# A change to a kernel

A Trainium2 kernel in raw Bass. Each change is traced through the code before it is run; then its result is given, and at the end why.

## The inputs

From the reference program:

~~~python
D_MODEL = 1024
BATCH = 1
SEQ = 256
DEPTH = 1
N_HEADS = 8
HEAD_DIM = D_MODEL // (2 * N_HEADS)
V_DIM = 2 * HEAD_DIM
ATT_QK_WIDTH = N_HEADS * 2 * HEAD_DIM
ATT_V_WIDTH = N_HEADS * V_DIM
ROPE_DIM = HEAD_DIM // 4
ROPE_THETA = 500000.0
Q_BLOCK = 128
POOL_WINDOWS = (2, 4, 8, 16)
N_POOL_GROUPS = 4
POOL_GROUP_IN = 128
POOL_WIDTH = N_POOL_GROUPS * POOL_GROUP_IN
POOL_GROUP_OUT = D_MODEL // N_POOL_GROUPS
N_BRANCHES = 2
D_FF = 4 * D_MODEL
IN_WIDTH = 2 * ATT_QK_WIDTH + ATT_V_WIDTH + POOL_WIDTH + N_BRANCHES * D_MODEL
RMS_EPS = 1e-6
MEM_LEN = 256
HEAD_DIM_2 = 64
NSA_HEADS = D_MODEL // 128
NSA_KV_HEADS = NSA_HEADS // 4
NSA_GROUP = NSA_HEADS // NSA_KV_HEADS
NSA_WIDTH = NSA_HEADS * HEAD_DIM_2
NSA_KV_WIDTH = NSA_KV_HEADS * HEAD_DIM_2
CMP_BLOCK = 32
CMP_STRIDE = 16
CMP_HIDDEN = 2 * HEAD_DIM_2
SLC_BLOCK = 64
N_SELECT = 8
WINDOW = 256
NSA_QBLOCK = SLC_BLOCK
GLA_HEADS = 4
GLA_DK = 64
GLA_DV = 128
GLA_KEY_WIDTH = GLA_HEADS * GLA_DK
GLA_GATE_RANK = 16
def setup_inputs(seed=0):
    out = dict(first_inputs(seed))
    for name, value in second_inputs(seed + 1).items():
        if name != "x":
            out[name + "_2"] = value
    return out
def setup_inputs(seed=0):
    import zlib
    import numpy as np
    out = dict(_drawn_inputs(seed))
    spreads = {}
    factors = {'lam_k1': 3.466,
     'lam_q2': 3.657,
     'subln_g': 5.096,
     'norm_mlp_g': 2.691,
     'ln_mix_g_2': 3.661,
     'nsa_gate_b_2': 5.892,
     'cmp_pos_k_2': 8.0,
     'gla_b_alpha_2': 3.26,
     'gla_norm_g_2': 8.0,
     'ln_x_g_2': 8.0,
     'ln_mem_g_2': 8.0,
     'ln_ffn_g_2': 13.692,
     'conv_b_2': 18.196,
     'ln_final_g_2': 7.948,
     'cmp_pos_v_2': 3.666}
    for name, (base, spread) in spreads.items():
        noise = np.random.default_rng([zlib.crc32(name.encode()), seed]).standard_normal(out[name].shape)
        drawn = base * np.exp(spread * noise) if base else spread * noise
        out[name] = __import__('jax').numpy.asarray(drawn.astype(out[name].dtype))
    for name, factor in factors.items():
        out[name] = (out[name] * factor).astype(out[name].dtype)
    return out
~~~

## The kernel

This version passes the check below. Parts that the changes do not touch are left out, as marked.

~~~python
import itertools
import math
from contextlib import ExitStack
import numpy as np
import concourse.bass as bass
from concourse import mybir
F32 = mybir.dt.float32
I32 = mybir.dt.int32
F32R = mybir.dt.float32r
ALU = mybir.AluOpType
ACT = mybir.ActivationFunctionType
AX = mybir.AxisListType.X
# ... lines 13 to 50 left out
def shape_constants():
    c = np.zeros((128, NCONST + NPOOL), np.float32)
# ... lines 53 to 58 left out
    put("cm", np.concatenate([np.zeros((128, 128)), np.where(causal, 0.0, -1e30)], 1))
# ... lines 60 to 62 left out
    end = np.arange(15) * 16 + 31
# ... lines 64 to 72 left out
    pool = np.zeros((128, 4, 3, 128), np.float64)
# ... lines 74 to 89 left out
    def wait_ge(self, sem, value):
        if value > self.seen.get(sem, 0):
            self.eng.wait_ge(sem, value)
            self.seen[sem] = value
class Own:
    def __init__(self, sem):
        self.sem, self.n = sem, 0
# ... lines 97 to 108 left out
        self.banks, self.after, self.full, self.read, self.eng = banks, after, full, read, eng
class Schedule:
    def __init__(self, A, full, read, s_unit):
        self.full, self.read, self.s_unit = full, read, s_unit
        self.steps, self.numbers, self.U = [], {}, {}
        self.last = [[] for _ in range(8)]
# ... lines 115 to 119 left out
        self.end = []
# ... lines 121 to 190 left out
        after = [w for b in banks for w in self.last[b]]
# ... lines 192 to 319 left out
    def weave(self, main, fill, ratio, until=None):
        acc = 0.0
        for _ in main:
# ... lines 323 to 328 left out
        for _ in fill:
            pass
    def weaved(self, main, fill, ratio):
        acc = 0.0
        for _ in main:
# ... lines 334 to 390 left out
        end = self.n_done + 4
# ... lines 392 to 412 left out
    def all(self, g):
        for _ in g:
# ... lines 415 to 437 left out
    def first_turns(self):
        for i in range(2):
            self.turn_ht(0, i, 0, "X", self.big)
            if i == 0:
                self.step("quarter_hi", k=0)
        for k in range(1, 4):
            self.step("quarter_hi", k=k)
        for i in range(2):
            self.step("quarter_lo", k=i)
            self.turn_lo(0, i, 0)
        for i in range(2):
            self.step("quarter_lo", k=2 + i)
# ... lines 450 to 461 left out
    def given(self, key, main):
        for _ in main:
# ... lines 464 to 471 left out
    def turns(self, key, name, g, bank, fill, lead=(1, 1)):
        for i in range(2):
            for _ in range(lead[i]):
# ... lines 475 to 478 left out
        for _ in fill:
# ... lines 480 to 525 left out
    def gates(self, g):
        for j in GATE_ORDER[2 * g:2 * g + 2]:
            for n, _ in enumerate(self.wide("gate", j, bank=self.gate)):
# ... lines 529 to 776 left out
    def run(self):
# ... lines 778 to 798 left out
        for _ in range(3):
# ... lines 800 to 802 left out
        for _ in range(3):
# ... lines 804 to 821 left out
        for _ in self.keys_and_queries():
# ... lines 823 to 826 left out
        for half in range(2):
            for i, _ in enumerate(self.wide("bn", half, K=4)):
# ... lines 829 to 869 left out
def two_blocks(nc, A, out):
    ctx = ExitStack()
    with ctx:
        def sb(name, *shape, dt=F32):
            return ctx.enter_context(nc.sbuf_tensor(name, list(shape), dt))
        def sem(name):
            return ctx.enter_context(nc.semaphore(name))
# ... lines 877 to 887 left out
        low = [both(f"low{i}", 128, UNIT) for i in range(NSLOT)]
        AR, ARr = both("AR", 128, 18432)
# ... lines 890 to 918 left out
        def ar(off, *shape):
            return part(AR, 18432, off, shape)
        def wk(off, *shape):
            return part(WK, 4096, off, shape)
        def ars(off, off2, *shape):
            return Split(part(ARr, 18432, off, shape), part(ARr, 18432, off2, shape), part(AR, 18432, off2, shape))
        def wks(off, off2, *shape):
            return Split(part(WKr, 4096, off, shape), part(WKr, 4096, off2, shape), part(WK, 4096, off2, shape))
        PS = ctx.enter_context(nc.psum_tensor("PS", [128, 8, 512], F32))
        def bank(use):
            return PS[:, use.banks[0], :]
# ... lines 930 to 932 left out
        GAIN = {0: G[0], 1: G[1], 2: G[2], 3: G[3]}
        G_MEM = G[4]
        CB = VC[:, 0, 48:70]
        BA = VC[:, 0, 70:72]
        POS = (VC[:, 0, 72:88], VC[:, 1, 66:82])
        CW = VC[:, 1, 0:66].rearrange("p (t c) -> p t c", t=3)
        Q = ar(0, 2, 1024)
        Kn = ar(2048, 2, 1024)
        QT = ar(4096, 8, 256)
        KT = ar(6144, 8, 256)
        V = ar(8192, 2, 1024)
        UP = ar(10240, 2, 512)
        DT = ar(11264, 4, 256)
        GT = ar(12288, 2, 2048)
        cs = ar(16384, 2, 4, 8)
        rt = ar(16448, 2, 2, 16, 8)
        pm = ar(2048, 4, 3, 128)
        AN = Q
        MG = Kn
        MT = ars(4096, 6144, 8, 256)
        ZT = ars(0, 8192, 32, 256)
        MEM = ar(16384, 2, 1024)
        MEMT = wks(0, 2048, 8, 256)
        lm = st[:, 16:32]
        nlam = lm[:, 4:5]
        QA = ar(0, 4, 256)
        KSW = ar(1024, 2, 256)
        VSW = ar(1536, 2, 2, 128)
        XC = ar(2048, 2, 256)
        XC2 = ar(5120, 2, 256)
        KCT = ar(4096, 2, 256)
        Z = ar(2560, 2, 16, 30)
        GN = ar(4000, 2, 24)
        AL = ar(3584, 256)
        QB = ar(4096, 2, 256)
        KB = ar(4608, 2, 256)
        EB = ar(5120, 2, 256)
        EN = ar(5632, 2, 256)
        EL = ar(6144, 2, 256)
        GAT = ar(6144, 256)
        VB = ar(6656, 2, 512)
        RB = ar(7680, 2, 512)
        MRG = ar(8704, 2, 2048)
        KX = ar(12800, 4, 256)
        VX = ar(13824, 2, 512)
        ONT = ars(2560, 14848, 4, 256)
        OGT = ars(15872, 16896, 4, 256)
        OG = XN[:].rearrange("p i n -> p (i n)")[:, 0:1024].rearrange("p (i n) -> p i n", i=2)
        QL = [part(ARr, 18432, at, (4, 512)) for at in (10752, 6656)]
        VN = XN[:, 0, 0:512].rearrange("p (b n) -> p b n", b=2)
        KC = ar(3840, 2, 15)
        VC2 = ar(3872, 2, 64)
        HC = ar(17920, 2, 30)
        HG, HY = ar(16896, 2, 128), ar(17152, 2, 128)
        Z2 = [ars(8704 + 480 * c, 2560 + 480 * c, 16, 30) for c in range(2)]
        AT = ar(17408, 4, 128)
        ALN = st[:, 96:128].rearrange("p (i n) -> p i n", i=2)
        SQ = [XN[:, 1, 512 * i:512 * i + 512].rearrange("p (h d) -> p h d", h=4) for i in range(2)]
        STATE = [None, EL[:, 0, :].rearrange("p (a e) -> p a e", a=2),
                 EL[:, 1, :].rearrange("p (a e) -> p a e", a=2),
                 XC[:, 0, :].rearrange("p (a e) -> p a e", a=2)]
        MX = ars(4096, 6144, 8, 256)
        QX = ar(0, 4, 256)
        OX = ars(1024, 2048, 4, 256)
        XRS = st[:, 114:116]
        FG = ar(15360, 1024)
        SQX = ar(16384, 2, 1024)
        UT = wk(3072, 2, 256)
        FT = ars(4096, 4096 + 5632, 22, 256)
        XG = ar(0, 2, 1024)
        cm = const("cm")
        dist = const("dist")
        cdist = const("cdist").rearrange("p (i n) -> p i n", i=2)
        cmask = const("cmask").rearrange("p (i n) -> p i n", i=2)
        SC = 128.0 ** -0.5
        full = [sem(f"full{b}") for b in range(8)]
        read = [sem(f"read{b}") for b in range(8)]
        loaded = [sem(f"loaded{i}") for i in range(NSLOT)]
        s_hi, s_lo, s_unit = sem("unit_hi"), sem("unit_lo"), sem("unit_end")
        own_act, own_dve, own_pool = sem("own_act"), sem("own_dve"), sem("own_pool")
# ... lines 1013 to 1019 stand in the diff
        s_out = sem("stored")
        s_eps, s_ssq, s_inv, s_rs, s_xn, s_hth, s_ht = (
            sem(n) for n in ("eps", "rms_sum", "rms_inv", "rms_root", "rows_scaled", "ht_hi", "ht_lo"))
        s_xsq, s_xinv, s_xrt = sem("x_sum"), sem("x_inv"), sem("x_root")
        s_rsq, s_rinv, s_xf = sem("raw_sum"), sem("raw_inv"), sem("x_final1")
        s_txg, s_tsq, s_tinv, s_trt = sem("gained"), sem("two_sums"), sem("two_inv"), sem("two_root")
        s_rope, s_angle, s_cs, s_lsum, s_lexp, s_nlam = (
            sem(n) for n in ("rope", "angle", "cos_sin", "lam_sum", "lam_exp", "nlam"))
        s_amx, s_aex, s_aw, s_an = sem("attn_max"), sem("attn_exp"), sem("attn_w"), sem("attn_rows")
        s_gp, s_p2 = sem("gate_subln"), sem("pool_gated")
        s_msq, s_mrs, s_mgd, s_mTh = sem("subln_inv"), sem("subln_root"), sem("merged"), sem("merged_hi")
        s_zsq, s_zhi, s_z = sem("z_square"), sem("z_hi"), sem("z_lo")
        s_msum, s_mrec, s_mrt, s_memn, s_mth, s_mt = (
            sem(n) for n in ("mem_sum", "mem_inv", "mem_root", "mem_rows", "mem_hi", "mem_lo"))
        s_zc, s_z2h, s_z2, s_cg1, s_cth, s_cg = (
            sem(n) for n in ("cmp_in", "cmp_in_hi", "cmp_in_lo", "cmp_poly", "cmp_tanh", "cmp_gelu"))
        s_gnt, s_gn = sem("nsa_gate_tanh"), sem("nsa_gate")
        s_gab, s_gsp, s_gcum, s_gex, s_gel, s_at = (
            sem(n) for n in ("gla_abs", "gla_log", "gla_cumsum", "gla_exp", "gla_scaled", "gla_masked"))
        s_gms, s_grs, s_grt, s_lao, s_ogh = (
            sem(n) for n in ("gla_inv", "gla_root", "gla_silu", "gla_out", "gla_out_hi"))
        s_rgain = sem("gla_silu_gained")
        s_nmx, s_nex, s_nw, s_onh = sem("nsa_max"), sem("nsa_exp"), sem("nsa_w"), sem("nsa_out_hi")
        s_mxa, s_mxh = sem("mix_sum"), sem("mix_hi")
        s_xqh = sem("xat_query")
        s_xrs, s_xmx, s_xw, s_oxh = sem("xat_scale"), sem("xat_max"), sem("xat_w"), sem("xat_out_hi")
        s_fg, s_fxg, s_fsq, s_finv, s_frt, s_fsc, s_fsa, s_fth = (
            sem(n) for n in ("load_ffn_gain", "ffn_gained", "ffn_sum", "ffn_inv", "ffn_root", "ffn_rows", "ffn_rows_act",
                             "ffn_turned_hi"))
        s_esq, s_einv, s_ert, s_ebias, s_fin2 = (
            sem(n) for n in ("end_sum", "end_inv", "end_root", "end_bias", "final_act"))
        s_xg = sem("end_gained")
        s_zcross = sem("z_cross")
        s_uc, s_yt, s_yh, s_yg, s_fh, s_f, s_fin = (
            sem(n) for n in ("conv_mid", "gelu_poly", "gelu_tanh", "gelu", "ffn_hi", "ffn_lo", "final"))
        S = Schedule(A, full, read, s_unit)
        U = S.U
        HT_STAGE = {"q": 0, "k": 0, "v": 0, "pool": 0, "gate": 0, "up": 1, "qa": 2, "kvc": 2, "kv": 2, "small": 2,
                    "qkb": 2, "vb": 2, "rb": 2, "merge": 2, "xq": 3}
        load_count, slot_sum = [], [0] * NSLOT
        for u, (_, _, _, pieces) in enumerate(S.plan):
            slot_sum[u % NSLOT] += 16 * len(pieces)
            load_count.append(slot_sum[u % NSLOT])
        RMS = {(s["src"], s["i"]): s.k + 1 for s in S.steps if s.name == "rms"}
        SCALED = {(s["stage"], s["i"]): s.k + 1 for s in S.steps if s.name == "scaled"}
        RESIDUAL = {1: "out", 3: "out2"}
        ROPE = {"q": 1, "k": 3}
        RAW = ("q", "k", "v", "pool", "gate")
        END_PARTS = (((0, 512), (512, 1024)), ((0, 512), (512, 768), (768, 1024)))
        END_COUNT = (0, 2)
        END = st[:, 0:16].rearrange("p (i n) -> p i n", i=2)
        def root(i):
            return st[:, 4 * i + 3:4 * i + 4]
        def half_root(i):
            return st[:, 116 + i:117 + i]
        HT_AT = {(s["stage"], s["i"], s["g"]): s.k + 1 for s in S.steps if s.name == "turn_ht"}
        def ht_count(stage, g):
            return max(HT_AT[stage, i, g] for i in range(2))
        def head_pair(n):
            i, g = divmod(n, 4)
            return ONT[:, g, i * 128:i * 128 + 128]
        def pair(n):
            return n // 2 % 2, 2 * (n // 4) + n % 2
        def subln_sums(g):
            return st[:, 64:96].rearrange("p (i n) -> p i n", i=2)[:, :, 4 * g:4 * g + 4]
        def subln_inverse(g):
            return st[:, 64:96].rearrange("p (i n) -> p i n", i=2)[:, :, 8 + 4 * g:12 + 4 * g]
        def pairs(ap):
            return ap.rearrange("p (v g d) -> p g v d", v=2, g=4)
        def query_low(u):
            return QL[u - S.units["qa"][0]]
        def weights(u):
            K, n = S.plan[u][1:3]
            slot = u % NSLOT
            if S.plan[u][0] == "qa":
                return Split(v3(high[slot][:], K, n), query_low(u), v3(low[slot][0][:], K, n))
            return Split(v3(high[slot][:], K, n), v3(low[slot][1][:], K, n), v3(low[slot][0][:], K, n))
        def copied(s):
            key, j = s["key"], s["j"]
            if s.name == "wide":
# ... lines 1100 to 1106 left out
        def tensor_program(eng):
            pe = Engine(eng)
            def mm(o, l, r, start, stop):
                return nc.tensor.matmul(o, l, r, start=start, stop=stop, skip_group_check=True)
            def mm3(o, l, r, start, stop):
                mm(o, l.hi, r.hi, start, False)
                mm(o, l.hi, r.lo, False, False)
                return mm(o, l.lo, r.hi, False, stop)
            def by_low_weights(o, l, k):
                mm(o[:, 0:256], l.lo, HT.hi[:, k, :], k == 0, False)
            def by_high_weights(o, l, k, stop):
                return mm(o, l.hi, HTP[:, k, :, :].rearrange("p a n -> p (a n)"), False, stop)
# ... lines 1119 to 1124 left out
            def unit_ready(u, k):
                if u == 0 and k % 2 == 0:
                    pe.wait_ge(s_ql, k // 2 + 1)
# ... lines 1128 to 1195 left out
            def quad(s):
# ... lines 1197 to 1201 left out
                for h in s["hs"]:
                    c = s["c"] + 128 * h
                    if key == "up":
                        o = PS[:, use.banks[h], :]
# ... lines 1206 to 1235 left out
            def attn_s(s):
# ... lines 1237 to 1244 left out
                bv = PS[:, 4:6, :].rearrange("p c (h n) -> p c h n", h=2)
                for hh in range(2):
                    for c in range(2):
                        h = 2 * hp + hh
                        m = mm(bv[:, c, hh, 0:kend], QT[64 * c:64 * c + 64, h, i * 128:i * 128 + 128],
# ... lines 1250 to 1264 left out
            def attn_v(s):
# ... lines 1266 to 1274 left out
                for hh in range(2):
                    for kt in range(nk):
                        j = hh * nk + kt
                        h = 2 * hp + hh
                        m = mm(bank(use)[:, 128 * hh:128 * hh + 128], wT[:, 128 * j:128 * j + 128],
                               V[:, kt, 128 * h:128 * h + 128], kt == 0, kt == nk - 1)
                m.then_inc(use.full[0], 1)
            def pool_d(s):
# ... lines 1283 to 1289 left out
                mm(bank(use)[:, 0:128], u[0], pm[:, g, 0, :], True, True)
                mm(bank(use)[:, 128:256], u[0], pm[:, g, 1, :], True, False)
                mm(bank(use)[:, 128:256], u[1], pm[:, g, 2, :], False, True).then_inc(use.full[0], 1)
            def pool_o(s):
# ... lines 1294 to 1299 left out
                for gg in range(2):
                    g = 2 * g2 + gg
                    m = mm(bank(use)[:, 256 * gg:256 * gg + 256], DT[:, g, i * 128:i * 128 + 128], wpool[:, g, :],
# ... lines 1303 to 1426 left out
            def cmp_o(s):
# ... lines 1428 to 1432 left out
                if c == 0:
                    m = mm(bank(use)[:, 0:30], w2[:, 0:2, :].rearrange("p a d -> p (a d)"), HC[:, c, :], True, True)
                else:
                    for h in range(2):
                        m = mm(bank(use)[32 * h:32 * h + 15, 0:64], HC[:, c, 15 * h:15 * h + 15], w2[:, 2, :], True, True)
# ... lines 1438 to 1452 left out
            def gla_a(s):
# ... lines 1454 to 1457 left out
                for c in range(2):
                    m = mm(bank(use)[:, 256 * c:256 * c + 256], walp[:, 128 * c:128 * c + 128], AL[0:16, :], True, True)
# ... lines 1460 to 1468 left out
            def gla_s(s):
# ... lines 1470 to 1474 left out
                for c in range(2):
                    for h in range(2):
                        for n in s["ns"]:
                            use = U["gs", n]
                            lo, at = 64 * (n % 2), 128 * c + 64 * h
                            m = mm(bank(use)[64 * h:64 * h + 64, 128 * c:128 * c + 128],
# ... lines 1481 to 1484 left out
            def gla_t(s):
# ... lines 1486 to 1489 left out
                for q in range(2):
                    for p in range(2):
                        use = U["gt", i, p]
                        rr = slice(64 * p, 64 * p + 64)
                        m = mm(bank(use)[:, 128 * q:128 * q + 128], EN[rr, q, 128 * i:128 * i + 128],
# ... lines 1495 to 1497 left out
            def gla_o(s):
# ... lines 1499 to 1502 left out
                for p in range(2):
                    use = U["go", i, p]
                    open_bank(use)
                    for q in range(2):
                        h = 2 * q + p
                        mm(bank(use)[:, 128 * q:128 * q + 128], AT[:, 2 * p + q, :],
                           VB[:, i, 128 * h:128 * h + 128], q == 0, False)
                for half in range(2):
# ... lines 1511 to 1514 left out
                    for q in range(2):
                        for p in range(2):
                            use = U["go", i, p]
                            m = mm(bank(use)[64 * half:64 * half + 64, 128 * q:128 * q + 128],
# ... lines 1519 to 1530 left out
            def nsa_s(s):
# ... lines 1532 to 1539 left out
                bv = PS[:, 4:6, :].rearrange("p c (h n) -> p c h n", h=2)
                for br in range(2):
                    for v in range(2):
                        q = QA[64 * v:64 * v + 64, g, i * 128:i * 128 + 128]
                        m = mm(bv[:, v, br, 0:kend], q, KSW[64 * v:64 * v + 64, br, 0:kend], True, True)
                m.then_inc(use.full[0], 1)
                pe.wait_ge(*U["co", 0].read)
                for v in range(2):
# ... lines 1548 to 1550 left out
                    mm(bank(use)[:, 0:15], q, KC[64 * v:64 * v + 64, 0, :], True, True).then_inc(use.full[0], 1)
# ... lines 1552 to 1567 left out
            def nsa_v(s):
# ... lines 1569 to 1580 left out
                for br in range(2):
                    for kt in range(nk):
                        j = br * nk + kt
                        for v in range(2):
                            wT = wk(2048 + 512 * v, 512)
                            mm(oo[v], VSW[:, br, kt, 64 * v:64 * v + 64], wT[:, 128 * j:128 * j + 128], j == 0, False)
                for v in range(2):
                    m = mm(oo[v], VC2[:, v, :], wk(3072, 128), False, True)
                m.then_inc(use.full[0], 1)
            def xat_s(s):
                h = s["h"]
                use = U["xs", h]
                open_bank(use)
                if h % 2 == 0:
                    pe.wait_ge(s_xqh, h // 2 + 1)
                else:
                    pe.wait_ge(*U["xq", h // 2, 0].read)
                for j in range(2):
                    pe.wait_ge(*U["kx", j, 0].read)
                bv = halves(bank(use))
                for i in range(2):
                    m = mm(bv[:, i, :], QX[:, h, i * 128:i * 128 + 128], KX[:, h, :], True, True)
                m.then_inc(use.full[0], 1)
            def xat_t(s):
                h = s["h"]
                use = U["xt", h]
                Sm = wk(512 * (h % 2), 2, 256)
                pe.wait_ge(s_xw, h + 1)
                open_bank(use)
                for i in range(2):
                    for mt in range(2):
                        at = 256 * mt + 128 * i
                        m = tr(bank(use)[:, at:at + 128], Sm[:, i, 128 * mt:128 * mt + 128])
                m.then_inc(use.full[0], 1)
            def xat_v(s):
                h = s["h"]
                use = U["xv", h]
                pT = wk(1024 + 512 * (h % 2), 2, 256)
                pe.wait_ge(*U["xt", h].read)
                for i in range(2):
                    pe.wait_ge(*U["vx", 0, i].read)
                open_bank(use)
                for mt in range(2):
                    m = mm(bank(use)[:, 0:256], VX[:, mt, 128 * h:128 * h + 128], pT[:, mt, :], mt == 0, mt == 1)
                m.then_inc(use.full[0], 1)
            def ffn_turn(s):
                i, g = s["i"], s["g"]
                use = U["ht", 4, i, g]
                pe.wait_ge(s_fsa if g else s_fsc, i + 1)
                open_bank(use)
                for k in range(4):
                    at = 512 * g + 128 * k
                    m = tr(bank(use)[:, 128 * k:128 * k + 128], XN[:, i, at:at + 128])
                m.then_inc(use.full[0], 1)
            def upt_high(s):
                i, g, u = s["i"], s["g"], s["u"]
                use = U["upt", i]
                w = weights(u)
                if g == 0:
                    open_bank(use)
                pe.wait_ge(s_fth, 2 * i + g + 1)
                for k in range(4 * g, 4 * g + 4):
                    unit_ready(u, k)
                    x, y = HT[:, k, i * 128:i * 128 + 128], w[:, k, :]
                    mm(bank(use)[:, 0:256], x.hi, y.hi, k == 0, False)
                    mm(bank(use)[:, 0:256], x.hi, y.lo, False, False)
            def upt_low(s):
                i, u = s["i"], s["u"]
                use = U["upt", i]
                w = weights(u)
                for k in range(8):
                    if k % 4 == 0:
                        pe.wait_ge(*U["ht", 4, i, k // 4].read)
                    x, y = HT[:, k, i * 128:i * 128 + 128], w[:, k, :]
                    m = mm(bank(use)[:, 0:256], x.lo, y.hi, False, k == 7)
                m.then_inc(use.full[0], 1)
            def upt_turn(s):
                use = U["up2", 0, 0]
                open_bank(use)
                for i in range(2):
                    pe.wait_ge(*U["upt", i].read)
                    for h in range(2):
                        m = tr(bank(use)[:, 256 * h + 128 * i:256 * h + 128 * i + 128], UT[:, i, 128 * h:128 * h + 128])
                m.then_inc(use.full[0], 1)
            def up2_m(s):
                use, h = U["up2", s["j"], s["p"]], s["h"]
                if h == 0:
                    open_bank(use)
# ... lines 1669 to 1674 stand in the diff
                       "small": small, "cmp_m": cmp_m, "cmp_t": cmp_t, "cmp_o": cmp_o, "gat": gat, "al": al,
                       "gla_a": gla_a, "gla_k": gla_k, "gla_s": gla_s, "gla_t": gla_t, "gla_o": gla_o,
                       "gla_T": gla_T, "nsa_s": nsa_s, "nsa_t": nsa_t, "nsa_v": nsa_v, "xat_s": xat_s,
                       "xat_t": xat_t, "xat_v": xat_v, "ffn_turn": ffn_turn, "upt_high": upt_high, "upt_low": upt_low,
                       "upt_turn": upt_turn, "up2_m": up2_m})
        def scalar_program(eng):
            act = Engine(eng)
            own = Own(own_act)
            def fn(o, i, f, bias=0.0, scale=1.0):
                return nc.scalar.activation(o, i, f, bias=bias, scale=scale)
            def fsum(o, i, f, total, bias=0.0, scale=1.0):
                return nc.scalar.activation(o, i, f, bias=bias, scale=scale, accum_out=total)
            def cp(o, i):
                return nc.scalar.activation(o, i, ACT.Copy, bias=0.0, scale=1.0)
            def evacuate(use, o, i):
                if use.eng == "act":
                    act.wait_ge(*use.full)
                    cp(o, i).then_inc(use.read[0], 1)
            def split_hi(s):
                u = s["u"]
                K, n = S.plan[u][1:3]
                half, slot = K * n // 2, u % NSLOT
                if u == 1 and 0 in s["parts"]:
                    act.wait_ge(s_w1, 16)
                else:
                    act.wait_ge(loaded[slot], load_count[u])
                if u >= NSLOT:
                    act.wait_ge(*S.end[u - NSLOT])
                if S.plan[u][0] == "qa":
                    w = weights(u)
                    for k in range(K):
                        m = cp(w.hi[:, k, :].rearrange("p (g v d) -> p g v d", g=4, v=2), pairs(w.f[:, k, :]))
                        if k % 2 == 1:
                            m.then_inc(s_hi, 1)
                    return
                for q in s["parts"]:
                    h = slice(half * q, half * q + half)
                    cp(high[slot][:, h], low[slot][0][:, h]).then_inc(s_hi, 1)
            def quarter_hi(s):
                k = s["k"]
                if k < 2:
                    act.wait_ge(s_w0[k], 16)
                else:
                    act.wait_ge(loaded[0], 16)
                h = slice(512 * k, 512 * k + 512)
                cp(high[0][:, h], low[0][0][:, h]).then_inc(s_hi if k % 2 else s_qh, 1)
            def warm(s):
                act.wait_ge(s_eps, 1)
                fn(eps[:, 1:2], eps[:, 0:1], ACT.Sqrt)
            def squares(i, j):
                h = slice(512 * j, 512 * j + 512)
                return fsum(XN[:, i, h], X[:, i, h], ACT.Square, st[:, 4 * i + j:4 * i + j + 1])
            def rms(s):
                i, src = s["i"], s["src"]
                for j in range(2):
                    act.wait_ge(*U["down2", i, j].read)
                    m = squares(i, j)
                m.then_inc(s_ssq, 1)
                act.wait_ge(s_inv, s.k + 1)
                fn(st[:, 4 * i + 3:4 * i + 4], st[:, 4 * i + 2:4 * i + 3], ACT.Sqrt, scale=1024.0).then_inc(s_rs, 1)
            def end_sums(s):
                i = s["i"]
                for n, (a, b) in enumerate(END_PARTS[i]):
                    if i == 1 and n > 0:
                        act.wait_ge(*U["end", n - 1].read)
                    else:
                        act.wait_ge(*U["down2", i, n].read)
                    fsum(XN[:, i, a:b], X[:, i, a:b], ACT.Square, END[:, i, n:n + 1]).then_inc(s_esq, 1)
                act.wait_ge(s_esq, END_COUNT[i] + len(END_PARTS[i]))
                act.wait_ge(s_ebias, i + 1)
                last = len(END_PARTS[i]) - 1
                fn(END[:, i, 5:6], END[:, i, last:last + 1], ACT.Sqrt, bias=END[:, i, 4:5],
                   scale=1.0 / 1024).then_inc(s_ert, 1)
            def final2(s):
                i = s["i"]
                act.wait_ge(s_xg, 2 * i + 2)
                act.wait_ge(s_einv, i + 1)
                fn(XN[:, i, 640:1024], XG[:, i, 640:1024], ACT.Copy, scale=END[:, i, 6:7]).then_inc(s_fin2, 1)
                act.wait_ge(s_fin2, i + 1)
                nc.scalar.dma_start(ov[:, i, 640:1024], XN[:, i, 640:1024]).then_inc(s_out, 16)
# ... lines 1755 to 1800 left out
            def tall(s):
# ... lines 1802 to 1804 left out
                if key == "up":
# ... lines 1806 to 1811 left out
                    cp(o.f, PS[:, use.banks[0]:use.banks[0] + 2, 256:512]).then_inc(s_zcross, 1)
# ... lines 1813 to 2122 left out
            run_steps({"split_hi": split_hi, "quarter_hi": quarter_hi, "warm": warm, "first_squares": first_squares, "first_roots": first_roots, "rms": rms, "turn_ht": turn_ht, "wide": wide, "tall": tall, "quad": quad,
# ... lines 2124 to 2131 left out
        def vector_program(eng):
# ... lines 2133 to 2167 left out
            def quarter_lo(s):
# ... lines 2169 to 2172 left out
                else:
                    dve.wait_ge(s_qh, k // 2 + 1)
                tt(low[0][1][:, h], low[0][0][:, h], high[0][:, h], ALU.subtract).then_inc(s_lo if k % 2 else s_ql, 1)
# ... lines 2176 to 2286 left out
            def tall(s):
# ... lines 2288 to 2290 left out
                if key == "up":
                    o = ZT[:, 2 * j:2 * j + 2, :]
                    dve.wait_ge(s_zcross, j + 1)
                    tt(o.f, PS[:, use.banks[0]:use.banks[0] + 2, 0:256], o.f, ALU.add).then_inc(use.read[0], 1)
# ... lines 2295 to 2366 left out
            def attn_s(s):
# ... lines 2368 to 2372 left out
                sv = PS[:, 4:6, :].rearrange("p c (h n) -> p (c h) n", h=2)[:, :, 0:kend]
# ... lines 2374 to 2694 left out
            def nsa_b(s):
# ... lines 2696 to 2702 left out
                bv = PS[:, 4:6, :].rearrange("p c (h n) -> p c h n", h=2)
# ... lines 2704 to 2768 left out
                dve.wait_ge(s_xrs, 1)
                stt(mx, mx, -1.0, XRS, ALU.mult, ALU.mult).then_inc(s_xmx, 1)
            def xat_w(s):
                h = s["h"]
                par = h % 2
                Sm = wk(512 * par, 2, 256)
                sm = st[:, 34 + 4 * par:36 + 4 * par]
                dve.wait_ge(*U["xs", h].read)
                nc.vector.reciprocal(sm, sm).then_inc(*own.up())
                dve.wait_ge(*own.now())
                for i in range(2):
                    m = ts(Sm[:, i, :], Sm[:, i, :], sm[:, i:i + 1], None, ALU.mult)
                m.then_inc(s_xw, 1)
            def xat_v(s):
                h = s["h"]
                use = U["xv", h]
                dve.wait_ge(s_oxh, h + 1)
                tt(OX[:, h, :].lo, bank(use)[:, 0:256], OX[:, h, :].hi, ALU.subtract).then_inc(use.read[0], 1)
            def ffn_inverse(s):
                i = s["i"]
                c = st[:, 4 * i:4 * i + 4]
                dve.wait_ge(s_fsq, 2 * i + 1)
                ts(c[:, 2:3], c[:, 0:1], 1024.0 * EPS, None, ALU.add).then_inc(*own.up())
                dve.wait_ge(s_fsq, 2 * i + 2)
                dve.wait_ge(*own.now())
                ts(c[:, 2:3], c[:, 2:3], c[:, 1:2], 1.0 / 1024, ALU.add, ALU.mult).then_inc(*own.up())
                dve.wait_ge(*own.now())
                nc.vector.reciprocal(c[:, 2:3], c[:, 2:3]).then_inc(s_finv, 1)
            def ffn_scaled(s):
                i = s["i"]
                dve.wait_ge(s_frt, i + 1)
                dve.wait_ge(s_fxg, 2 * i + 1)
                ts(XN[:, i, 0:512], XN[:, i, 0:512], root(i), None, ALU.mult).then_inc(s_fsc, 1)
            def ffn_low(s):
                i, g = s["i"], s["g"]
                use = U["ht", 4, i, g]
                o = HT[:, 4 * g:4 * g + 4, i * 128:i * 128 + 128]
                dve.wait_ge(s_fth, 2 * i + g + 1)
                tt(o.lo, bank(use).rearrange("p (k n) -> p k n", k=4), o.hi, ALU.subtract).then_inc(use.read[0], 1)
            def up2_c(s):
                j = s["j"]
                use = U["up2", j, 0]
                Um = wk(1024 * (j % 3), 2, 256)
                dve.wait_ge(s_uc, j + 1)
                for h in range(2):
                    ch = 2 * j + h
                    u = bank(use)[:, 256 * h:256 * h + 256]
                    stt(Um[:, h, 1:256], u[:, 0:255], CW[:, 1, ch:ch + 1], Um[:, h, 1:256], ALU.mult,
                        ALU.add).then_inc(*own.up())
                    dve.wait_ge(*own.now())
                    m = stt(Um[:, h, 2:256], u[:, 0:254], CW[:, 0, ch:ch + 1], Um[:, h, 2:256], ALU.mult, ALU.add)
                m.then_inc(use.read[0], 1)
            def up2_t(s):
                j = s["j"]
                use = U["up2", j, 1]
                o = FT[:, 2 * j:2 * j + 2, :]
                Y = wk(1024 * (j % 3) + 512, 2, 256)
                dve.wait_ge(s_yg, j + 1)
                dve.wait_ge(*use.full)
                tt(o.f, Y, halves(bank(use)), ALU.mult).then_inc(use.read[0], 1)
                dve.wait_ge(s_fh, j + 1)
                tt(o.lo, o.f, o.hi, ALU.subtract).then_inc(s_f, 1)
            def end_sums(s):
                i = s["i"]
                dve.wait_ge(s_esq, END_COUNT[i] + 1)
                if i == 0:
                    ts(END[:, 0, 4:5], END[:, 0, 0:1], 1.0 / 1024, EPS, ALU.mult, ALU.add).then_inc(s_ebias, 1)
                else:
                    ts(END[:, 1, 4:5], END[:, 1, 0:1], 1.0 / 1024, EPS, ALU.mult, ALU.add).then_inc(*own.up())
                    dve.wait_ge(s_esq, END_COUNT[1] + 2)
                    dve.wait_ge(*own.now())
                    stt(END[:, 1, 4:5], END[:, 1, 1:2], 1.0 / 1024, END[:, 1, 4:5], ALU.mult, ALU.add).then_inc(s_ebias, 1)
                    for n in range(2):
                        dve.wait_ge(*U["end", n].read)
                    gained(1, 1)
                dve.wait_ge(s_ert, i + 1)
                nc.vector.reciprocal(END[:, i, 6:7], END[:, i, 5:6]).then_inc(s_einv, 1)
            def final2(s):
                i = s["i"]
                dve.wait_ge(s_einv, i + 1)
# ... lines 2849 to 2854 stand in the diff
                       "turn_qk": turn_qk, "attn_s": attn_s, "attn_w": attn_w, "attn_v": attn_v, "pool_d": pool_d,
                       "pool_o": pool_o, "merge_s": merge_s, "merge_m": merge_m, "merge_t": merge_t, "tiles": tiles,
                       "raw_inverse": raw_inverse, "rows": rows, "end_rows": end_rows, "mem_norm": mem_norm, "mem_t": mem_t,
                       "final1": final1, "kv": kv, "small": small, "cmp_z": cmp_z, "cmp_h": cmp_h, "cmp_g": cmp_g, "cmp_t": cmp_t,
                       "cmp_o": cmp_o, "gat": gat, "al": al, "gla_a": gla_a, "gla_c": gla_c, "gla_m": gla_m, "gla_u": gla_u,
                       "gla_x": gla_x, "gla_n": gla_n, "gla_r": gla_r, "gla_T": gla_T, "nsa_b": nsa_b, "nsa_w": nsa_w,
                       "nsa_l": nsa_l, "mix_turn": mix_turn, "xat_s": xat_s, "xat_w": xat_w, "xat_v": xat_v, "ffn_gain": ffn_gain, "ffn_inverse": ffn_inverse, "ffn_scaled": ffn_scaled,
                       "ffn_low": ffn_low, "up2_c": up2_c, "up2_t": up2_t, "end_sums": end_sums, "final2": final2})
        def gpsimd_program(eng):
            pool = Engine(eng)
            own = Own(own_pool)
            def tt(o, a, b, op):
                return nc.gpsimd.tensor_tensor(o, a, b, op)
            def ts(o, a, s1, s2):
                return nc.gpsimd.tensor_scalar(o, a, s1, s2, ALU.mult, ALU.add)
            def dma(d, s):
                return nc.gpsimd.dma_start(d, s)
            def rows_of(v):
                return v.rearrange("(k p) -> k p", p=128)
            def across(v, n):
                return v.broadcast_to([128, n])
            def load_pm(s):
                for i in range(2):
                    for g in range(2):
                        pool.wait_ge(*U["kT", i, g].read)
                dma(AR[:, 2048:2048 + NPOOL], A["shape_constants"][:, NCONST:NCONST + NPOOL]).then_inc(s_pm, 16)
            def load_grow(s):
                pool.wait_ge(s_p2, 4)
                dma(grow[:], across(A["final_norm_g"].rearrange("(a n) -> a n", a=1), 1024)).then_inc(s_grow, 16)
            def load_mem(s):
                for i in range(2):
                    for g in range(2):
                        pool.wait_ge(*U["mT", i, g].read)
                pool.wait_ge(*U["up", 3, 0].full)
                dma(MEM, A["mem_2"][0].rearrange("(i p) d -> p i d", p=128)).then_inc(s_mem, 16)
            def load_grow2(s):
                pool.wait_ge(s_xf, 4)
                dma(grow[:], across(A["ln_final_g_2"].rearrange("(a n) -> a n", a=1), 1024)).then_inc(s_grow2, 16)
            def load_ffn_gain(s):
                pool.wait_ge(*U["bn", 1, 1].full)
                for half in range(2):
                    pool.wait_ge(*U["bg", half, 1].full)
                dma(FG, across(A["ln_ffn_g_2"][0:1], 1024)).then_inc(s_fg, 16)
            def kvc_in(s):
                xcs = (XC, XC2)
                pool.wait_ge(*U["kvc", 0, 0].read)
                for c in range(2):
                    for h in range(2):
                        src = KCT[64 * h:64 * h + 64, c, :]
                        dma(xcs[c][0:64, h, :], src).then_inc(s_xc[c], 16)
                        dma(xcs[c][64:128, h, 0:255], src[:, 1:256]).then_inc(s_xc[c], 16)
                pool.wait_ge(*U["cols",].read)
                for c in range(2):
                    pool.wait_ge(s_xc[c], 16 * 4)
                    for h in range(2):
                        for half in range(2):
                            sv = xcs[c][:, h, 16 * half:16 * half + 240].rearrange(
                                "p (n j e) -> p j n e", n=15, j=8)[:, :, :, 0]
                            m = tt(Z[:, c, 8 * half:8 * half + 8, 15 * h:15 * h + 15], sv,
                                   POS[c][:, 8 * half:8 * half + 8].unsqueeze(2).broadcast_to([128, 8, 15]), ALU.add)
                    m.then_inc(s_zc, 1)
            def gain_apart(s):
                pool.wait_ge(s_fg, 16)
                pool.wait_ge(s_fxg, 3)
                pool.wait_ge(*U["xo", 1, 1].read)
                tt(XN[:, 1, 512:1024], X[:, 1, 512:1024], FG[:, 512:1024], ALU.mult).then_inc(s_fxg, 1)
            def up2_g(s):
                j = s["j"]
                Um = wk(1024 * (j % 3), 2, 256)
                Y = wk(1024 * (j % 3) + 512, 2, 256)
                pool.wait_ge(*U["up2", j, 0].read)
                tt(Y, Um, Um, ALU.mult).then_inc(*own.up())
                pool.wait_ge(*own.now())
                ts(Y, Y, 0.044715, 1.0).then_inc(*own.up())
                pool.wait_ge(*own.now())
                tt(Y, Y, Um, ALU.mult).then_inc(s_yt, 1)
                pool.wait_ge(s_yh, j + 1)
                ts(Y, Y, 0.5, 0.5).then_inc(*own.up())
                pool.wait_ge(*own.now())
                tt(Y, Y, Um, ALU.mult).then_inc(s_yg, 1)
            pool.wait_ge(s_ql, 1)
# ... lines 2936 to 3027 left out
~~~

## The check

Each version is built for the chip and then run in the instruction-level simulator with its race detector on. The run must end, and the outputs must be finite and agree with the reference within bounds. A version can fail by a data race, a semaphore race, a deadlock, NaN or inf, wrong values, a read of memory that it has not written, or a refusal by the build. The simulator fills memory that was never written with NaN and refuses most reads of bytes that still belong to an earlier tile. The race detector takes semaphore waits and drains, with what follows from them, as order. Queue order serves between TensorE's matmuls and transposes, except in the row-tile case below; on another engine it does not order a compute instruction's write after an earlier compute instruction's read, whatever the distance. It also counts as data races, when nothing orders them, two engines on one PSUM bank and 32-partition quadrant, reads included; two matmuls from different row tiles of one tiling mode into one bank and quadrant; and two Pool instructions in which different Q7 cores both read or both write the same 16 partitions, the cores being counted from each operand's start partition. A wait on an engine's compute instruction covers its earlier compute instructions. Most reads of SBUF or PSUM bytes last written under another tensor's name are refused, padding included.

## Change 1, to the kernel above

~~~diff
--- before.py
+++ after.py
@@ -1013,7 +1013,7 @@
         s_x = [[sem(f"load_x{i}{j}") for j in range(2)] for i in range(2)]
         s_w0 = [sem(f"load_quarter{k}") for k in range(2)]
         s_w1 = sem("load_second")
-        s_qh, s_ql = sem("quarter_hi"), sem("quarter_lo")
+        s_qh, s_ql, s_zeros = sem("quarter_hi"), sem("quarter_lo"), sem("zeros")
         s_id, s_g0, s_cst, s_vr, s_pos, s_lam = (sem("load_" + n) for n in ("id", "g0", "cst", "vr", "pos", "lam"))
         s_bc, s_ws, s_pm, s_grow, s_mem, s_grow2 = (sem("load_" + n) for n in ("bc", "ws", "pm", "grow", "mem", "grow2"))
         s_xc = [sem("load_xc0"), sem("load_xc1")]
@@ -1669,6 +1669,9 @@
                 m = turned(bank(use)[:, 256 * h:256 * h + 256], s["u"], 128 * h, 8, "up2")
                 if h == 1:
                     m.then_inc(use.full[0], 1)
+            pe.wait_ge(s_zeros, 1)
+            for _ in range(8):
+                mm(PS[:, 7, :], ARr[:, 0:128], ARr[:, 128:640], True, True)
             run_steps({"gain0": gain0, "turn_ht": turn_ht, "wide": wide, "tall": tall, "quad": quad, "columns": columns,
                        "turn_qk": turn_qk, "attn_s": attn_s, "attn_t": attn_t, "attn_v": attn_v, "pool_d": pool_d,
                        "pool_o": pool_o, "merge_t": merge_t, "tiles": tiles, "rows": rows, "end_rows": end_rows, "mem_t": mem_t, "mix_turn": mix_turn, "kv": kv,
@@ -2849,6 +2852,7 @@
                 dve.wait_ge(s_xg, 2 * i + 2)
                 ts(XN[:, i, 0:256], XG[:, i, 0:256], END[:, i, 6:7], None, ALU.mult).then_inc(s_fin, 1)
                 ts(XN[:, i, 256:640], XG[:, i, 256:640], END[:, i, 6:7], None, ALU.mult).then_inc(s_fin, 1)
+            nc.vector.memset(ARr[:, 0:640], 0.0).then_inc(s_zeros, 1)
             nc.vector.memset(eps[:, 0:1], 1.0).then_inc(s_eps, 1)
             run_steps({"split_lo": split_lo, "quarter_lo": quarter_lo, "gain0": gain0, "first_roots": first_roots, "rms": rms, "scaled": scaled, "two_sums": two_sums, "two_gained": two_gained, "turn_ht": turn_ht, "turn_lo": turn_lo, "wide": wide,
                        "tall": tall, "quad": quad, "columns": columns, "angles": angles, "lam": lam,
~~~

### Trace

1. The diff has three hunks.
 - Hunk 1 adds one semaphore, `s_zeros`, beside `s_qh` and `s_ql`.
 - Hunk 2, in `tensor_program` before `run_steps`, adds `pe.wait_ge(s_zeros, 1)` and eight matmuls with stationary `ARr[:, 0:128]`, moving `ARr[:, 128:640]` and output `PS[:, 7, :]`, each with start and stop True.
 - Hunk 3, in `vector_program` before the `eps` memset, adds `nc.vector.memset(ARr[:, 0:640], 0.0).then_inc(s_zeros, 1)`.

2. Semaphore budget. Do the visible `sem(...)` calls come near the limit? Counting them: 16 for `full` and `read`, 3 unit, 3 own, 23 for the loads, `s_qh`, `s_ql` and `s_xc`, then 96 from `s_out` to `s_fin`, giving 141, plus NSLOT for `loaded`. The new one makes 142 plus NSLOT. NSLOT is left out, but each slot holds full-unit buffers, so it is small. One more is likely within the limit.

3. Order on `s_zeros`. One increment by 1 from VectorE and one wait for 1 on TensorE appear; the name is new, so no other line touches it. Value before: 0; after the memset completes: 1. The increment sits on the producing instruction, so it is a completion signal. Deadlock? The memset has no wait in front of it in the printed lines before `run_steps`, so it can run at once. TensorE's wait is met whatever the other engines do.

4. Are all bytes read by the matmuls written? The memset covers columns 0 to 639 on 128 partitions. The stationary operand reads 0 to 127, the moving one 128 to 639, which is 512 columns. Both are under the name `ARr`, the name the memset writes. No column is left over.

5. Shapes. K = 128, M = 128, N = 512, output 512 fp32 = 2048 bytes = exactly one bank. Both operands come from the `r` view, which `Split` uses for the hi and lo operands of other matmuls. That fits the moving limit of 512 for all dtypes in the Trainium skill's TensorE page. Memset legality: VectorE writing SBUF, start at column 0, a 4-byte dtype. VectorE already writes `r` views through `tt(low[0][1][:, h], ...)`. Whether the builder takes a memset with this dtype is not shown; the Trainium skill does not say. This stays a residual risk.

6. Who next writes `AR` columns 0 to 639? `Q = ar(0, 2, 1024)` covers 0 to 2047, and later `ZT`, `QA`, `XG` reuse the area. Can the writer of `Q` overtake the eight reads? The printed evacuation form is `act.wait_ge(*use.full)` before `cp`; that count comes from a matmul issued after the eight, and a wait on an engine's compute instruction covers its earlier compute instructions. The same chain (memset, `s_zeros`, TensorE, `full`) orders a ScalarE write after the memset. The actual lines that evacuate q are left out, but its values come out of PSUM and must follow a q matmul. No printed early load touches this range: `load_pm` starts at 2048, and `cs`, `rt` sit at 16384 and above.

7. Are stale zeros read under the wrong name later? A region read as `AR` would need its own write in the passing code, since otherwise it would have read memory that was never written. The zeros are replaced by the write of `Q` before any such read.

8. Bank 7. Does a first user of bank 7 collide? The scheduled users are TensorE matmuls and transposes, which follow in queue order; the readers wait on `full`. All eight added matmuls use the whole array rows, so they are one row tile among themselves. The shorter-K matmuls of `attn_s` come after q and k evacuation, far behind, and work on banks 4 and 5.

9. Do the set written-bits spoil a later group? `by_low_weights` starts on `o[:, 0:256]` with `k == 0`, then `by_high_weights` writes all 512 columns with start False. Columns 256 to 511 depend on cleared bits. If such a group were the first in bank 7, those bits would now be set, with data 0. The Trainium skill's PSUM page states that a first matmul clears the bits of the whole 2 KiB bank over the quadrants written, so the columns are overwritten; and adding to zero would give the same numbers. Zero times zero also leaves no NaN.

10. Neighbours. On VectorE the next instruction writes `eps[:, 0:1]`, a different tensor. On TensorE the steps follow with their own waits unchanged; no wait was removed.

11. Weighing: no ordering fault follows from the printed lines. The riskiest new access is the read of `ARr[:, 0:640]` against the later write of `Q`, closed by `act.wait_ge(*use.full)` on a later TensorE instruction. The remaining doubt is a build refusal of the memset dtype. The forecast is that the version passes.

Verdict before the run: it passes the check (chance of passing: 77 in 100).

### Result

The version was refused by the build.

~~~text
AssertionError: memset: ap has dtype dt.float32r, which MEMSET cannot write (the compiler back end fails NEFF generation with NCC_IXCG864, an ISA check); memset a float32 bitcast of the access pattern instead, ap.bitcast(dt.float32), which fills it with the constant's float32 bits (a float32r matmul truncates the low 12 mantissa bits of whatever the tile holds)
  line 3029, in kernel: two_blocks(nc, args, o)
  line 3003, in two_blocks: block.vector(vector_program)
  line 2855, in vector_program: nc.vector.memset(ARr[:, 0:640], 0.0).then_inc(s_zeros, 1)
~~~

## Trying a fix

Step 5 named this doubt: the build refuses line 2855, `nc.vector.memset(ARr[:, 0:640], 0.0)`, because MEMSET cannot write `dt.float32r`. The repair needs a float32 view that keeps the name `ARr`, which the matmuls read; memsetting `AR` would change that name.

~~~diff
--- before.py
+++ after.py
@@ -2853,5 +2853,5 @@
                 ts(XN[:, i, 0:256], XG[:, i, 0:256], END[:, i, 6:7], None, ALU.mult).then_inc(s_fin, 1)
                 ts(XN[:, i, 256:640], XG[:, i, 256:640], END[:, i, 6:7], None, ALU.mult).then_inc(s_fin, 1)
-            nc.vector.memset(ARr[:, 0:640], 0.0).then_inc(s_zeros, 1)
+            nc.vector.memset(ARr[:, 0:640].bitcast(F32), 0.0).then_inc(s_zeros, 1)
             nc.vector.memset(eps[:, 0:1], 1.0).then_inc(s_eps, 1)
             run_steps({"split_lo": split_lo, "quarter_lo": quarter_lo, "gain0": gain0, "first_roots": first_roots, "rms": rms, "scaled": scaled, "two_sums": two_sums, "two_gained": two_gained, "turn_ht": turn_ht, "turn_lo": turn_lo, "wide": wide,
~~~

The bitcast gives MEMSET a float32 output over the same 640 columns, as the message advises, and zero has the same bits in either dtype. The matmuls still read `ARr` after `s_zeros` reaches 1. The refusal may have hidden a race with a left-out early user of these columns or of bank 7, or a name mismatch if the bitcast view counts as another tensor. Both seem unlikely, so a pass is expected. Chance of passing: 83 in 100.

The patched version passed the check.

The run confirms that the build takes a memset of the bitcast view and that the order and values pass; the patched version was not run on a chip. The patch cures the fault and gives up nothing: all eight matmuls and 640 columns stay. "The repair needs a float32 view that keeps the name `ARr`" is too strong: the run shows that such a view suffices, not that it is needed. Zeros written into `ARr` by another instruction were not tried.

## Why change 1 failed

The rule that decides the case comes from the message: MEMSET cannot write a `dt.float32r` view, and a float32 bitcast of the same access pattern is allowed. The assertion is raised while `vector_program` is traced, so nothing ran. Before the change the only printed memset wrote `eps[:, 0:1]`; the printed writes into `r` views, such as `tt(low[0][1][:, h], ...)`, are other instructions, which this refusal does not name.

On a chip. The build refuses this version, so no program exists and nothing reaches a chip.

The trace in hindsight. Step 5 met the deciding question and left it open. "Memset legality: VectorE writing SBUF, start at column 0, a 4-byte dtype" tests the element size, not whether MEMSET can write the dtype, and `tt(low[0][1][:, h], ...)`, true as a fact about tensor_tensor, is no evidence for memset. Step 11 named the right refusal but put the forecast on a pass.

The printed code offered a warning: `F32R = mybir.dt.float32r`, the pair `AR, ARr = both("AR", 128, 18432)`, and the one other printed memset, which is not on an `r` view.

The refused build tested nothing of steps 6, 8 and 9. The patched version, with the same matmuls over the same columns, passed, and no fault of order, bank or values showed in it.

To carry over. When a change adds a memset, check the dtype of the view it is given: the builder refuses MEMSET on a float32r view, even though tensor_tensor on such a view stands in the same passing kernel.
